# A change to a kernel

A Trainium2 kernel in Tile. Each change is traced through the code before it is run; then its result is given, and at the end why.

## The inputs

From the reference program:

~~~python
D_MODEL = 1024
BATCH = 1
SEQ = 256
DEPTH = 2
GRID_W = 64
CTX_LEN = 256
N_ATT_HEADS = 4
ATT_HEAD_DIM = 64
ATT_V_DIM = 2 * ATT_HEAD_DIM
QK_WIDTH = N_ATT_HEADS * 2 * ATT_HEAD_DIM
ATT_WIDTH = N_ATT_HEADS * ATT_V_DIM
CONV_WIDTH = D_MODEL // 4
CONV_WIDTH_K = 3
FOURIER_WIDTH = D_MODEL // 4
FOURIER_GROUPS = 4
FOURIER_GROUP_DIM = FOURIER_WIDTH // FOURIER_GROUPS
MIX_WIDTH = ATT_WIDTH + CONV_WIDTH + FOURIER_WIDTH
IN_WIDTH = 2 * QK_WIDTH + ATT_WIDTH + 3 * CONV_WIDTH + FOURIER_WIDTH
SPLITS = (QK_WIDTH, 2 * QK_WIDTH, 2 * QK_WIDTH + ATT_WIDTH,
          2 * QK_WIDTH + ATT_WIDTH + CONV_WIDTH,
          2 * QK_WIDTH + ATT_WIDTH + 2 * CONV_WIDTH,
          2 * QK_WIDTH + ATT_WIDTH + 3 * CONV_WIDTH)
D_FF = 4 * D_MODEL
Q_BLOCK = 128
ROPE_BASE = 10000.0
LN_EPS = 1e-5
RMS_EPS = 1e-5
DEEPNORM_ALPHA = (2 * DEPTH) ** 0.25
DEEPNORM_BETA = (8 * DEPTH) ** -0.25
EPS = 1e-6
MLA_HEADS = D_MODEL // 128
MLA_NOPE = 64
MLA_ROPE = 32
MLA_V = 64
def setup_inputs(seed=0):
    out = dict(first_inputs(seed))
    for name, value in second_inputs(seed + 1).items():
        if name != "x":
            out[name + "_2"] = value
    return out
def setup_inputs(seed=0):
    import zlib
    import numpy as np
    out = dict(_drawn_inputs(seed))
    spreads = {}
    factors = {'diff_lambda': 2.741,
     'subln_w': 8.0,
     'conv_b': 8.0,
     'ada_b_2': 2.877,
     'norm1_g_2': 4.324,
     'norm2_g_2': 3.803,
     'mla_q_norm_2': 8.0,
     'mla_w_uq_2': 2.79,
     'mla_kv_norm_2': 8.0,
     'mla_q_g_2': 8.0,
     'mla_k_g_2': 8.0,
     'cv_dw_b_2': 8.0,
     'cv_ln_g_2': 6.69,
     'cv_ln_b_2': 8.0,
     'rw_w2_2': 6.889,
     'rw_a2_2': 3.237,
     'rw_k_k_2': 5.409,
     'rw_k_a_2': 4.45,
     'rw_r_k_2': 3.6,
     'rw_gn_g_2': 8.0,
     'rw_gn_b_2': 8.0,
     'na_q_g_2': 8.0,
     'na_k_g_2': 8.0,
     'na_rpb_2': 8.0}
    for name, (base, spread) in spreads.items():
        noise = np.random.default_rng([zlib.crc32(name.encode()), seed]).standard_normal(out[name].shape)
        drawn = base * np.exp(spread * noise) if base else spread * noise
        out[name] = __import__('jax').numpy.asarray(drawn.astype(out[name].dtype))
    for name, factor in factors.items():
        out[name] = (out[name] * factor).astype(out[name].dtype)
    return out
~~~

## The kernel

This version passes the check below. Parts that the changes do not touch are left out, as marked.

~~~python
NF = 18
import math
from contextlib import ExitStack, contextmanager
import numpy as np
import concourse.bass as bass
import concourse.tile as tile
from concourse import mybir
F32 = mybir.dt.float32
F32R = mybir.dt.float32r
BF = mybir.dt.bfloat16
I32 = mybir.dt.int32
U32 = mybir.dt.uint32
AF = mybir.ActivationFunctionType
OP = mybir.AluOpType
AX = mybir.AxisListType
PSUM = bass.MemoryType.PSUM
D = 1024
# ... lines 18 to 20 left out
class Pack:
    def __init__(self):
        self.parts, self.at, self.n = [], {}, 0
    def add(self, name, a):
# ... lines 25 to 28 left out
        self.parts.append(full)
        self.n += a.shape[1]
    def array(self):
        return np.ascontiguousarray(np.concatenate(self.parts, 1))
class Packed:
    def __init__(self):
        self.parts, self.at, self.n = [], {}, 0
    def add(self, a, blocks, rows=None, where=()):
        rows = rows or a.shape[0]
        for r0 in range(0, a.shape[0], rows):
            for c0, w in blocks:
                z = a[r0:r0 + rows, c0:c0 + w].reshape(rows // 128, 128, w).transpose(1, 0, 2)
                self.at[(*where, r0, c0)] = (self.n, rows // 128, w)
                self.parts.append(z.reshape(-1))
                self.n += z.size
    def array(self):
        return np.ascontiguousarray(np.concatenate(self.parts))
# ... lines 46 to 58 left out
def lay_out(inp):
# ... lines 60 to 167 left out
    ss = -np.sin(2 * np.pi * (np.outer(tok, tok) % T) / T) / 16
    c1.add("dft_c", cs.reshape(2, 128, T).transpose(1, 0, 2).reshape(128, 512))
    c1.add("dft_s", ss.reshape(2, 128, T).transpose(1, 0, 2).reshape(128, 512))
# ... lines 171 to 196 left out
    for d, (st, inc) in enumerate((((s_ < t_), (s_ <= t_)), ((s_ > t_), (s_ >= t_)))):
        both = np.concatenate([-1.0 * st, inc], 1)
        both[64:] = np.concatenate([inc, -1.0 * st], 1)[64:]
        c3.add(f"gram{d}", np.concatenate([-1.0 * st, both], 1))
# ... lines 201 to 214 left out
class Kernel:
    def __init__(self, ctx, tc, a, cols, csts):
# ... lines 217 to 228 left out
        self.X = [None] * 4
        self.saved = self.dram.tile([2, 128, D], F32, name="saved")
# ... lines 231 to 233 left out
        self.small = ctx.enter_context(tc.tile_pool(name="small", bufs=4))
# ... lines 235 to 243 left out
    def dense(self, ring=3, slots=None, side=None):
        with ExitStack() as st:
            if slots is None:
                self.wp = st.enter_context(self.pool("wp"))
            else:
                ps = [st.enter_context(self.pool(f"ring{i}", side)) for i in range(len(slots))]
                self.slots = [ps[i] for i in slots]
            if slots is None:
                self.tmp = st.enter_context(self.pool("tmp"))
# ... lines 253 to 262 left out
    def pool(self, name, side=None):
        return self.tc.tile_pool(name=name, bufs=1, side=side, reuse_waits="tile")
    def open_x(self, tbs):
        self.xpool = ExitStack()
        p = self.xpool.enter_context(self.pool("xp", "right"))
        for tb in tbs:
            self.X[tb] = p.tile([128, D], F32, name=f"X{tb}")
# ... lines 270 to 301 left out
    def mod_split(self, h, l, src, scale, bias, which, he=None):
        nc = self.nc
        t = self.tmp.tile([128, 512], F32, name="tf", bufs=3)[:, :src.shape[1]]
# ... lines 305 to 327 left out
    def parts(self, src, le=None):
# ... lines 329 to 338 left out
    def by_features(self, src, ah, al, n, evac, halves=False, raw=None, le=None):
# ... lines 340 to 342 left out
        for part in (slice(n // 2, n), slice(0, n // 2)) if halves else (slice(0, n),):
            for f in range(0, w, 128):
                fw = min(128, w - f)
                if f not in ps:
                    ps[f] = self.psum(self.bank()), self.parts(raw[:, :, f:f + fw], le)
# ... lines 348 to 359 left out
    def by_pairs(self, src, ah, al, tbs, evac, ks=None):
        raw = self.load(src)
        kt, w = raw.shape[1], raw.shape[2]
        ws = [self.parts(raw[:, k0:min(k0 + 4, kt)]) for k0 in range(0, kt, 4)]
        for tp in tbs:
            ps = self.psum(self.bank())
            for i in range(2):
                ts = slice((tp * 2 + i) * 128, (tp * 2 + i + 1) * 128)
# ... lines 368 to 374 left out
            evac(tp, ps[:, :2 * w].rearrange("p (a b) -> p a b", a=2))
        self.fill(self.rate)
    def by_tokens(self, srcs, ah, al, tbs, evac, ks=None):
# ... lines 378 to 383 left out
        for n, (raw, k0, i) in enumerate(pairs):
            kn, w = min(2, raw.shape[1] - i), raw.shape[2]
            wh, wl = self.parts(raw[:, i:i + kn])
# ... lines 387 to 406 left out
    def rstd(self, var, eps, n=1, scale=1.0, out=None, eng=None):
        eng = eng or self.nc.vector
        s = self.small.tile([128, 32], F32, name="rstd", bufs=2)[:, :n] if out is None else out
        w = self.small.tile([128, 2, 32], F32, name="rsw", bufs=2)
        h, t = w[:, 0, :n], w[:, 1, :n]
        eng.tensor_scalar(h, var, -0.5 * scale, -0.5 * eps, OP.mult, OP.add)
        eng.tensor_scalar(s.bitcast(I32), h.bitcast(I32), -0.5, float(0x5f3759df - 2 ** 30 - 2 ** 22), OP.mult, OP.add)
        for _ in range(3):
            if n == 1:
                eng.tensor_scalar(t, s, s, h, OP.mult, OP.mult)
                eng.tensor_scalar(s, t, 1.5, s, OP.add, OP.mult)
            else:
                eng.tensor_tensor(t, s, s, OP.mult)
                eng.tensor_tensor(t, t, h, OP.mult)
                eng.scalar_tensor_tensor(s, t, 1.5, s, OP.add, OP.mult)
        return s
    def mods(self, w, l, b, cx, cc, name):
        m = dict(name=name, done=-1, limit=-1)
        m["row"] = [self.dram.tile([2, D], F32, name=f"modr{name}{i}") for i in range(2)]
        self.fillers.append((m, self.mods_steps(m, w[l], f"{b}{l}", cx, cc)))
        return m
    def mods_steps(self, m, w, b, cx, cc):
# ... lines 429 to 431 left out
        sl = self.small.tile([128, KT, 32], F32, name="sil", bufs=1)
# ... lines 433 to 437 left out
        for bank in range(3):
# ... lines 439 to 446 left out
            mr = self.small.tile([128, 512], F32, name="modrow", bufs=1)
            nc.scalar.copy(mr, ps)
            pt = self.psum()
            for s in range(4):
                self.transpose(pt[:, s * 128:(s + 1) * 128], mr[:, s * 128:(s + 1) * 128])
            v = pt.rearrange("p (s g r) -> p s g r", s=4, g=4)
            cs = slice(bank * 4, bank * 4 + 4)
            bias = self.cols[:, o + 16 * bank:o + 16 * bank + 16].rearrange("p (s g) -> p s g", s=4)
            c = m["col"][:, cs]
            nc.vector.tensor_tensor(c, v[:, :, :, 0:2], bias[:, :, :, None].to_broadcast([128, 4, 4, 2]), OP.add)
            nc.vector.tensor_scalar(m["col1"][:, cs], c, 1.0, None, OP.add)
            for sec, bk, g0 in ((0, 1, 0), (1, 2, 2)):
                if bk == bank:
                    gc = self.small.tile([128, 2, 2, 4], F32, name="gatec", bufs=1)
                    nc.vector.tensor_copy(gc, c[:, :, g0:g0 + 2].rearrange("p s g v -> p v g s"))
                    pt = self.psum()[:16, :128]
                    self.transpose(pt, gc.rearrange("p v g s -> p (v g s)"))
                    mr = self.small.tile([128, 512], F32, name="modrow", bufs=1)[:16, :128]
                    nc.scalar.copy(mr, pt)
                    nc.scalar.dma_start(m["row"][sec].rearrange("v (k f) -> (v k) f", f=128), mr)
            m["done"] = bank
            yield
    def mod_weights(self, src):
        if self.modpool:
            ws = [self.modpool() for _ in range(4)]
            for g, wt in enumerate(ws):
                self.nc.sync.dma_start(wt, src[:, g * 512:(g + 1) * 512])
            return ws
        wt = self.raw((1, 2048))[:, 0]
        self.last_load = self.nc.sync.dma_start(wt, src)
        return wt
    def fill(self, n=1):
        for _ in range(n):
            while self.fillers:
                m, steps = self.fillers[0]
                if m["name"] == "a0" and not self.between:
                    if self.nfill >= NF:
                        return
                    self.nfill += 1
                if m["done"] >= m["limit"] and m["done"] < 2:
                    return
                try:
                    next(steps)
                    break
                except StopIteration:
                    self.fillers.pop(0)
    def want(self, m, bank):
        m["limit"] = max(m["limit"], bank)
    def need(self, m, bank):
        self.want(m, bank)
        while m["done"] < bank:
            self.fill()
    def mcol(self, m, sec, kt, v, one=False):
        j = 2 * sec + kt // 4
        return m["col1" if one else "col"][:, (j // 4) * 4 + kt % 4, j % 4, v:v + 1]
    def row_in(self, src, out):
        return self.nc.scalar.dma_start(out, src[None, :].to_broadcast([out.shape[0], src.shape[0]]))
WBUFS = 4
HBUFS = 3
WIDE = ("pd", "pS", "pt", "pd", "pS")
BANKS = {"ps": 2, "pS": 2, "pt": 1, "pd": 2, "pm": 1}
AO = (0, 2, 3, 1)
WK = (6, 7, 4, 5, 0, 1, 2, 3)
WV = ((1, 0), (0,))
TB = {1: (0, 1), 2: (2, 3, 0, 1)}
FA, FW, FE = (0, 0), (1, 1), (0, 0)
BF = (4, 2, 4)
RM, LL = "pp", (0, 0, 0, 0)
NE = (0, 0, 1, 1)
class Block1(Kernel):
# ... lines 517 to 523 stand in the diff
        out = self.small.tile([128, 2], F32, name="bsd")
        es = dict(v=self.nc.vector, p=self.nc.gpsimd)
        return mv, [self.rstd(mv[:, i, 1:2], 1e-5, 1, out=out[:, i:i + 1], eng=es[RM[i]]) for i in range(2)]
    def normalize(self, tp):
        nc = self.nc
        mv, r = self.moments(tp)
        for i in range(2):
            x = self.X[2 * tp + i]
            if NE[2 * tp + i]:
                b = self.small.tile([128, 1], F32, name="bms")
                nc.gpsimd.tensor_scalar(b, mv[:, i, 0:1], -1.0, r[i], OP.mult, OP.mult)
                nc.scalar.activation(x, x, AF.Identity, scale=r[i], bias=b)
            else:
                nc.vector.tensor_scalar(x, x, mv[:, i, 0:1], r[i], OP.subtract, OP.mult)
    def last_norm(self, gb):
        nc = self.nc
        mv, r = self.moments(0)
        for i in range(2):
            nc.vector.scalar_tensor_tensor(self.X[i], self.X[i], mv[:, i, 0:1], gb[:, 0], OP.subtract, OP.mult)
        for i in range(2):
            nc.vector.scalar_tensor_tensor(self.X[i], self.X[i], r[i], gb[:, 1], OP.mult, OP.add)
    def gain_and_shift(self, tp, gb, eng):
        for i in range(2):
            x = self.X[2 * tp + i]
            eng.tensor_tensor(x, x, gb[:, 0], OP.mult)
            eng.tensor_tensor(x, x, gb[:, 1], OP.add)
    def by_kt(self, m, sec, v, one=False):
        j = 2 * sec
        b, g = j // 4, j % 4
        return m["col1" if one else "col"][:, b * 4:b * 4 + 4, g:g + 2, v].rearrange("p s g -> p g s")
    def affine(self, m, ng, sc, name):
        G = self.small.tile([128, 2, KT], F32, name=name, bufs=1)
        o, _ = self.col_at[ng]
        for v in range(2):
            self.nc.vector.tensor_tensor(G[:, v].rearrange("p (g s) -> p g s", g=2), self.by_kt(m, sc, v, True),
                                         self.cols[:, o:o + 8].rearrange("p (g s) -> p g s", g=2), OP.mult)
        return G
    def fold(self, m, sh, sc, ln):
        G, B = self.affine(m, f"{ln[0]}_g{ln[1]}", sc, "LG"), self.affine(m, f"{ln[0]}_b{ln[1]}", sc, "LB")
        for v in range(2):
            b = B[:, v].rearrange("p (g s) -> p g s", g=2)
            self.nc.vector.tensor_tensor(b, b, self.by_kt(m, sh, v), OP.add)
        return G, B
    def to_features(self, v, GB, h, l):
        G, B = GB
        vs = slice(v * 256, (v + 1) * 256)
        for k in range(0, KT, 2):
            ps = self.psum()
            for k2 in range(2):
                for i in range(2):
                    self.transpose(ps[:, k2 * 256 + i * 128:k2 * 256 + (i + 1) * 128],
                                   self.X[2 * v + i][:, (k + k2) * 128:(k + k2 + 1) * 128])
            for k2 in range(2):
                self.mod_split(h[:, k + k2, vs], l[:, k + k2, vs], ps[:, k2 * 256:(k2 + 1) * 256],
                               G[:, v, k + k2:k + k2 + 1], B[:, v, k + k2:k + k2 + 1], k2)
    def block1(self, mods):
        with self.pool("w4", "right") as self.fourth:
            self.need(mods[0], 0)
            for l in range(2):
                self.layer1(l, mods[l])
        self.fourth = None
    def layer1(self, l, m):
        nc, tc, a, tmp = self.nc, self.tc, self.a, self.tmp
        last = l == 1
        nt = 2 if last else 4
        tok, nv = nt * 128, nt // 2
        self.need(m, 0)
# ... lines 591 to 593 left out
        with ExitStack() as st:
            self.wide = "pd",
            self.mixer1(l, m, nt, st.enter_context(self.pool("att")))
        with ExitStack() as st:
# ... lines 598 to 600 left out
            self.mlp1(l, m, nt, st.enter_context(self.pool("mlp")))
    def mixer1(self, l, m, nt, at_pool):
        nc, tc, a, tmp, att = self.nc, self.tc, self.a, self.tmp, at_pool
# ... lines 604 to 611 left out
        ds_ = self.small.tile([128, 4], F32, name="dsum", bufs=1)
        nc.vector.tensor_reduce(ds_[:, 0:2], dp, AX.X, OP.add)
# ... lines 614 to 617 left out
        sub = self.small.tile([128, 1], F32, name="sub", bufs=1)
# ... lines 619 to 666 left out
        def attention(qb, kbs):
# ... lines 668 to 670 left out
            for h in range(4):
                rc = self.small.tile([128, 4], F32, name="rc")
                p = [att.tile([128, 512], F32, name="p", bufs=4) for _ in range(2)]
                for j in range(2):
# ... lines 675 to 677 left out
                    nc.vector.tensor_reduce(rc[:, j:j + 1], S[:, :nk * 128], AX.X, OP.max, negate=True)
                    nc.scalar.activation(p[j][:, :nk * 128], S[:, :nk * 128], AF.Exp, bias=rc[:, j:j + 1],
                                         accum_out=rc[:, 2 + j:3 + j])
# ... lines 681 to 693 left out
            ms = self.small.tile([128, 4], F32, name="ms")
            sq = tmp.tile([128, 512], F32, name="tf", bufs=3)
            nc.scalar.activation(sq, O, AF.Square)
            nc.vector.tensor_reduce(ms, sq.rearrange("p (h d) -> p h d", h=4), AX.X, OP.add)
            r = self.rstd(ms, 1e-5, 4, 1.0 / 128)
            o = tmp.tile([128, 512], F32, name="tf", bufs=3)
            nc.vector.tensor_tensor(o.rearrange("p (h d) -> p h d", h=4), O.rearrange("p (h d) -> p h d", h=4),
                                    r[:, :, None].to_broadcast([128, 4, 128]), OP.mult)
            pt = self.psum()
            for h in range(4):
                self.transpose(pt[:, h * 128:(h + 1) * 128], o[:, h * 128:(h + 1) * 128])
            nc.scalar.activation(mix[:, 0:4, qb * 128:(qb + 1) * 128], pt.rearrange("p (h d) -> p h d", h=4), AF.Copy,
                                 scale=sub)
        def conv(f, s, u, gb):
            ts = slice(s * T, (s + 1) * T)
            y = mix[:, 4 + f, ts]
            nc.vector.tensor_scalar(y, u[:, f, ts], self.col(f"convw{l}1", f), self.col(f"convb{l}", f), OP.mult, OP.add)
            for t, lo, hi in ((0, 1, T), (2, 0, T - 1)):
                nc.vector.scalar_tensor_tensor(y[:, lo:hi], u[:, f, s * T + lo + t - 1:s * T + hi + t - 1],
                                               self.col(f"convw{l}{t}", f), y[:, lo:hi], OP.mult, OP.add)
            nc.gpsimd.tensor_tensor(y, y, gb[:, f, ts], OP.mult)
        def fourier(f, s, fT):
            AB = att.tile([128, 2, 256], F32, name="ab", bufs=1)
            ps = self.psum()
            for i in range(2):
                self.mm(ps[:, i * 256:(i + 1) * 256], fT[:, f, s * T + i * 128:s * T + (i + 1) * 128],
                        self.c("dft_d"), True, True)
            nc.scalar.copy(AB, ps.rearrange("p (a b) -> p a b", a=2))
            ps = self.psum()
            n = 0
            for i in range(2):
                for w, nm in ((0, "dft_c"), (1, "dft_s")):
                    self.mm(ps[:, :T], AB[:, i, w * 128:(w + 1) * 128], self.c(nm)[:, i * T:(i + 1) * T], n == 0, n == 3)
                    n += 1
            nc.scalar.copy(mix[:, 6 + f, s * T:(s + 1) * T], ps[:, :T])
        def plain(c0):
            t = att.tile([128, 2, 512], F32, name="uf", bufs=2)
            self.by_features(W(c0), ahs, als, tok, lambda f, ps: nc.scalar.copy(t[:, f, :tok], ps[:, :tok]))
            return t
        def times_gc(f, ps):
            nc.vector.tensor_tensor(u[:, f, :tok], u[:, f, :tok], ps[:, :tok], OP.mult)
        order = AO if l == 0 else (0, 1)
        att_ = lambda n: attention(order[n], range(2, 4) if order[n] > 1 else range(4))
        att_(0)
        if l == 0:
            for i in range(2):
                for x, n in ((self.X[i], "x"), (self.X[2 + i], "ctx")):
                    tc.keep_in_program_order(nc.scalar.dma_start(x, a[n][i * 128:(i + 1) * 128]))
        fT = plain(2304)
        att_(1)
        for s in range(nv):
            for f in range(2):
                fourier(f, s, fT)
        if not last:
            att_(2)
        u = plain(1536)
        if not last:
            att_(3)
        self.by_features(W(2048), ahs, als, tok, times_gc)
        gb = plain(1792)
        for s in range(nv):
            for f in range(2):
                conv(f, s, u, gb)
        ah = tmp.tile([128, KT, 512], F32R, name="ah", bufs=1)
        al = tmp.tile([128, KT, 512], F32R, name="al", bufs=1)
        ahs, als = [ah[:, k] for k in range(KT)], [al[:, k] for k in range(KT)]
        for v in WV[last]:
            vs = slice(v * 256, (v + 1) * 256)
            for k in WK:
                self.split(ah[:, k, vs], al[:, k, vs], mix[:, k, vs], nc.gpsimd, nc.vector)
        self.fill(FA[last])
        self.rate = FW[last]
        self.need(m, 1)
# ... lines 767 to 773 stand in the diff
            self.residual(tb, j, t)
        self.wide = WIDE
        for j in range(2):
            cs = slice(j * 512, (j + 1) * 512)
            self.by_tokens(self.halves(a["w_out"], j * 512, l), ahs, als, TB[nv], evac, WK)
        self.fill(FE[last])
        self.rate = 1
    def residual(self, tb, j, t):
        nc = self.nc
        x = self.X[tb][:, j * 512:(j + 1) * 512]
        nc.vector.scalar_tensor_tensor(x, x, ALPHA, t, OP.mult, OP.add)
        nc.vector.bn_stats(self.stats[tb][:, j], x)
    def mlp1(self, l, m, nt, mlp):
        nc, tc, a, tmp = self.nc, self.tc, self.a, self.tmp
        tok, nv = nt * 128, nt // 2
        last = l == 1
        def rows(n):
            t = self.tmp.tile([128, 2, D], F32, name="gb", bufs=1)
            for i, k in enumerate(("_g", "_b")):
                tc.keep_in_program_order(self.row_in(a[n + k][l], t[:, i]))
            return t
        gb = rows("ln1")
        self.need(m, 2)
        GB = self.fold(m, 3, 4, ("ln1", l))
        ah = tmp.tile([128, KT, 512], F32R, name="ah", bufs=1)
        al = tmp.tile([128, KT, 512], F32R, name="al", bufs=1)
        ahs, als = [ah[:, k] for k in range(KT)], [al[:, k] for k in range(KT)]
        self.fill(BF[2 * l])
        for v in range(nv)[::-1]:
            self.normalize(v)
            self.to_features(v, GB, ah, al)
        for v in range(nv)[::-1]:
            self.gain_and_shift(v, gb, nc.gpsimd)
        self.ln2 = rows("ln2")
        G = mlp.tile([128, 2, D], F32, name="G")
        for v in range(nv):
            self.row_in(m["row"][1][v], G[:, v])
        acc = mlp.tile([128, 4, D], F32, name="acc", bufs=1)
        for c in range(4):
            hh, hl = [], []
            def act(f, ps):
                t = tmp.tile([128, 512], F32, name="tf", bufs=3)
                nc.scalar.activation(t[:, :tok], ps[:, :tok], AF.Relu)
                nc.vector.scalar_tensor_tensor(t[:, :tok], ps[:, :tok], 0.0, t[:, :tok], OP.max, OP.mult)
                h1 = mlp.tile([128, 512], F32R, name="hh", bufs=8)
                l1 = mlp.tile([128, 512], F32R, name="hl", bufs=8)
                self.split(h1[:, :tok], l1[:, :tok], t[:, :tok], nc.gpsimd, nc.vector)
                hh.append(h1)
                hl.append(l1)
            def add(tb, ps):
                ac = acc[:, tb, cs]
                if c == 0:
                    nc.scalar.copy(ac, ps)
                else:
                    nc.vector.tensor_tensor(ac, ps, ac, OP.add)
                if c == 3:
                    nc.vector.tensor_tensor(ac, ac, G[:, tb // 2, cs], OP.mult)
                    self.residual(tb, j, ac)
            for j in range(4):
                self.by_features(a["w_up"][l, 0, c * 1024 + j * 256], ahs, als, tok, act,
                                 c == j == 0 and nv == 2, None, nc.gpsimd if c == j == 0 and LL[2 * l] else None)
            if last and c == 3:
                self.even_begin()
            for j in range(2):
                cs = slice(j * 512, (j + 1) * 512)
                self.by_tokens(self.halves(a["w_down"], j * 512, l, first=c * 1024), hh, hl, TB[nv], add)
        for v in range(nv)[::-1] if not last else ():
# ... lines 841 to 850 left out
class Even(Block1):
    def rms_scaled(self, tb, out):
        nc = self.nc
        ss = self.small.tile([128, 1], F32, name="ss")
        nc.scalar.activation(out, self.X[tb], AF.Square, accum_out=ss)
        r = self.rstd(ss, 1e-6, 1, 1.0 / D, self.small.tile([128, 1], F32, name="xrs"))
        nc.vector.tensor_scalar(out, self.X[tb], r, None, OP.mult)
    def features(self, m, G, xn, ah, al, streams=(1, 0)):
        for s in streams:
            ss = slice(s * T, (s + 1) * T)
            for i in range(2):
                self.rms_scaled(2 * s + i, xn[s][:, i])
            for k in range(0, KT, 2):
# ... lines 864 to 868 left out
                for k2 in range(2):
                    self.mod_split(ah[:, k + k2, ss], al[:, k + k2, ss], ps[:, k2 * T:(k2 + 1) * T],
                                   G[:, s, k + k2:k + k2 + 1], self.mcol(m, 0, k + k2, s), k2)
    def head_norm(self, z, w, gain=None, eps=1e-6, r=None):
        nc = self.nc
        H = z.shape[1]
        ms = self.small.tile([128, 32], F32, name="hms", bufs=2)[:, :H]
        g = 512 // w // 4 * 4
        for h in range(0, H, g):
            sq = self.psum()[:, :g * w].rearrange("p (h d) -> p h d", h=g)
            nc.scalar.activation(sq, z[:, h:h + g], AF.Square)
            nc.vector.tensor_reduce(ms[:, h:h + g], sq, AX.X, OP.add)
        r_ = self.rstd(ms, eps, H, 1.0 / w, r)
# ... lines 882 to 894 left out
    def softmax_t(self, S, n, pool, scale=None, p=None):
        nc = self.nc
        rc = self.small.tile([128, 2], F32, name="rc")
        if p is None:
            p = pool.tile([128, 512], F32, name="p", tag=self.ptag[0], bufs=self.ptag[1])
        nc.vector.tensor_reduce(rc[:, 0:1], S[:, :n], AX.X, OP.max, negate=True)
        if scale is not None:
            nc.vector.tensor_tensor(rc[:, 0:1], rc[:, 0:1], scale, OP.mult)
        nc.scalar.activation(p[:, :n], S[:, :n], AF.Exp, bias=rc[:, 0:1], scale=1.0 if scale is None else scale,
                             accum_out=rc[:, 1:2])
# ... lines 905 to 910 left out
    def even_begin(self):
        nc, a, tmp, m = self.nc, self.a, self.tmp, self.m2[0]
# ... lines 913 to 918 left out
        xn = tmp.tile([128, 2, D], F32, name="xn1", bufs=1)
        self.features(m, self.eG, [None, xn], self.eh, self.el, [1])
    def even(self, m):
# ... lines 922 to 925 left out
        with ExitStack() as st:
            ev = self.ev = st.enter_context(self.pool("ev"))
            self.last_norm(self.ln2)
            self.features(m, self.eG, [self.tmp.tile([128, 2, D], F32, name="xn0", tag="gb", bufs=1)], self.eh, self.el, [0])
# ... lines 930 to 968 left out
            with self.later(CLATE, "ps"):
                at = ev.tile([16, T], F32, name="afft", tag="rope", bufs=1)
                self.rt[1] = self.choose(1, self.rx, at, (lambda n, dt: self.spare, "tf"), ("xh0", "xh1", "xl0", "xl1"))
            self.even_out(0, m)
            self.le = None
    def even_in(self, m):
        nc, a, ev, tmp = self.nc, self.a, self.ev, self.tmp
# ... lines 976 to 982 left out
        for c in range(2):
            sg = [tmp.tile([128, 512], F32, name="tf", bufs=3) for _ in range(2)]
# ... lines 985 to 1006 left out
        def latents(c0, k0, gain, g0, ms):
            def evac(f, ps):
                sq = tmp.tile([128, 512], F32, name="tf", bufs=3)
                nc.scalar.activation(sq, ps, AF.Square)
                t = tmp.tile([128, 512], F32, name="tf", bufs=3)
                nc.vector.tensor_scalar(t, ps, self.col(gain, g0 + f), None, OP.mult)
                self.split(lat_h[:, k0 + f], lat_l[:, k0 + f], t)
                for i in range(4):
                    self.mm(ms[:, 2 * i:2 * i + 2], sq[:, i * 128:(i + 1) * 128], one, g0 + f + i == 0, True)
            self.by_features(W(c0), ahs, als, 512, evac)
        def mean_root(ms, n):
            r = self.small.tile([128, 4], F32, name=f"lr{n}", bufs=1)
            return self.rstd(ms.rearrange("p (i t) -> p i t", t=2)[:, :, 0], 1e-6, 4, 1.0 / n, r)
        ms = self.psum()[:, :8]
        latents(384, 0, "kvnorm", 0, ms)
        rk = mean_root(ms, 256)
# ... lines 1023 to 1030 left out
        kt = tmp.tile([128, 512], F32, name="tf", bufs=3)[:64]
# ... lines 1032 to 1038 left out
        ms = self.psum()[:, :8]
        latents(0, 2, "qnorm", 0, ms)
        latents(256, 4, "qnorm", 2, ms)
        rq = mean_root(ms, 384)
# ... lines 1043 to 1054 left out
        flat = lambda z, tp: z[:, 2 * tp:2 * tp + 2].rearrange("p t h d -> p (t h) d")
        for tp in (1, 0):
            for i in range(2 * tp, 2 * tp + 2):
                nc.gpsimd.tensor_copy(K[:, i, :, 64:96], KR[:, i, None].to_broadcast([128, 8, 32]))
            self.head_norm(flat(K, tp), 96)
# ... lines 1060 to 1066 left out
        for tp in (1, 0):
            self.head_norm(flat(Q, tp), 96, r=self.er[:, 2 * tp:2 * tp + 2].rearrange("p t h -> p (t h)"))
# ... lines 1069 to 1073 left out
    def even_heads(self):
# ... lines 1075 to 1079 left out
        for h in range(8):
            qk = []
            for w in range(2):
# ... lines 1083 to 1086 left out
                for s in (1, 0):
                    ss = slice(s * T, (s + 1) * T)
                    if (s, w) in QC:
                        nc.vector.tensor_scalar(t[:, ss], ps[:96, ss], self.eg[:, s, w:w + 1], None, OP.mult)
                    else:
                        nc.scalar.activation(t[:, ss], ps[:96, ss], AF.Copy, scale=self.eg[:, s, w:w + 1])
# ... lines 1093 to 1125 left out
    def even_mix(self, s):
        nc, a, ev, tmp = self.nc, self.a, self.ev, self.tmp
# ... lines 1128 to 1134 left out
        for i in range(2):
            ps = self.psum(EP_)
            for f in range(4):
                self.transpose(ps[:, f * 128:(f + 1) * 128], CO[:, f, i * 128:(i + 1) * 128])
            st6 = self.small.tile([128, 6], F32, name="cst6")
            nc.vector.bn_stats(st6, ps)
            mv = self.small.tile([128, 2], F32, name="bmv")
            nc.vector.bn_aggr(mv, st6)
            r = self.rstd(mv[:, 1:2], 1e-6)
            nc.vector.tensor_scalar(cn[:, i], ps, mv[:, 0:1], r, OP.subtract, OP.mult)
        for f in range(0, 4, 2):
            ps = self.psum(EP_)
            for f2 in range(2):
                for i in range(2):
                    self.transpose(ps[:, f2 * T + i * 128:f2 * T + (i + 1) * 128], cn[:, i, (f + f2) * 128:(f + f2 + 1) * 128])
            for f2 in range(2):
                nc.scalar.activation(mix[:, 4 + f + f2], ps[:, f2 * T:(f2 + 1) * T], AF.Silu,
                                     scale=self.col("cvg", f + f2), bias=self.col("cvb", f + f2))
        (ph, th), (pl, tl) = ((ev, "lath"), (ev, "cv")) if s else ((tmp, "ah"), (tmp, "al"))
        h = ph.tile([128, KT, T], F32R, name=th, bufs=1)
        l = pl.tile([128, KT, T], F32R, name=tl, bufs=1)
        for k in (4, 6, 0, 2):
            self.split(h[:, k:k + 2], l[:, k:k + 2], mix[:, k:k + 2], nc.gpsimd, nc.vector)
        self.act[s] = h, l
    def add_gated(self, g, gv, v, j, ps):
        nc = self.nc
        cs = slice(j * 256, (j + 1) * 256)
        t = self.tmp.tile([128, 2, 256], F32, name="tf", bufs=3)
        nc.vector.tensor_tensor(t, ps, g[:, gv, None, cs].to_broadcast([128, 2, 256]), OP.mult)
        for i in range(2):
            x = self.X[v * 2 + i][:, cs]
            nc.vector.tensor_tensor(x, x, t[:, i], OP.add)
    def gated_add(self, m, which, W, ahs, als, v, g):
        nc = self.nc
        self.row_in(m["row"][which][v], g[:, 0])
        def evac(tb, ps):
            cs = slice(j * 512, (j + 1) * 512)
            t = self.tmp.tile([128, 512], F32, name="tf", bufs=3)
            nc.vector.tensor_tensor(t, ps, g[:, 0, cs], OP.mult)
            x = self.X[v * 2 + tb][:, cs]
            nc.vector.tensor_tensor(x, x, t, OP.add)
            self.route_block(2 * v + tb, j)
        for j in range(2):
            self.by_tokens(self.halves(W, j * 512), ahs, als, range(2), evac)
EXTRA = 13
CLATE = 1000
class Moe(Even):
    RING = ((0, 5, 6, 7, 4, 3, 11, 12, 13, 1, 2, 8, 9, 10), range(17))
    SIDE = ("right", None)
    def routing(self, i, m, nv):
        nc, a, pool = self.nc, self.a, self.tmp
        self.need(m, 2)
        q = self.rt = dict(n=0, parts=4, G=self.affine(m, f"n2g{i}", 4, "G2"))
        rt = pool.tile([128, 8, 16], F32, name="router", bufs=1)
        nc.scalar.dma_start(rt, a["router"][:, i * 128:(i + 1) * 128].rearrange("p (k e) -> p k e", k=8))
        q["GR"] = pool.tile([128, 2, 8, 16], F32, name="gr", bufs=1)
        sr = pool.tile([128, 8, 16], F32, name="sr", bufs=1)
        s = self.small.tile([128, 2, 16], F32, name="srs", bufs=1)
        on = pool.tile([128, 128], F32, name="on", bufs=1)
        nc.gpsimd.memset(on, 1.0)
        q["one"] = self.small.tile([16, 128], F32R, name="one", bufs=1)
        nc.gpsimd.tensor_copy(q["one"], on[:16])
        for v in range(nv):
            nc.gpsimd.tensor_tensor(q["GR"][:, v], rt, q["G"][:, v, :, None].to_broadcast([128, 8, 16]), OP.mult)
            sh = m["col"][:, 4:8, 2:4, v].rearrange("p s g -> p g s")[:, :, :, None].to_broadcast([128, 2, 4, 16])
            nc.vector.tensor_tensor(sr.rearrange("p (g s) e -> p g s e", g=2), rt.rearrange("p (g s) e -> p g s e", g=2),
                                    sh, OP.mult)
            nc.vector.tensor_reduce(s[:, v], sr.rearrange("p k e -> p e k"), AX.X, OP.add)
        q["c"] = self.small.tile([128, 2, 16], F32, name="lgc", bufs=1)
# ... lines 1204 to 1210 stand in the diff
        t = self.tmp.tile([128, 2, 2, 128], F32, name="tf", bufs=3)
        ps = self.psum()
        p4 = ps.rearrange("p (k i t) -> p k i t", k=2, i=2)
        for i in range(2):
            x = self.X[2 * tp + i]
            for k in range(2):
                self.transpose(p4[:, k, i], x[:, (2 * j + k) * 128:(2 * j + k + 1) * 128])
        nc.scalar.copy(t, p4)
        for i in range(2):
            tb = 2 * tp + i
            for k in range(2):
# ... lines 1222 to 1235 stand in the diff
        for k in range(4):
# ... lines 1237 to 1250 stand in the diff
        nc.vector.tensor_tensor(l3, l3, q["c"][:, v, None, :].to_broadcast([128, 2, 16]), OP.add)
        mx = self.small.tile([128, 2, 2], F32, name="lmx")
        af = p.tile([128, 2, 16], F32, name="aff")
        nc.vector.tensor_reduce(mx[:, :, 0], l3, AX.X, OP.max)
        nc.vector.tensor_tensor(af, l3, mx[:, :, 0:1].to_broadcast([128, 2, 16]), OP.subtract)
        ex = nc.scalar.activation(af, af, AF.Exp)
        nc.vector.tensor_reduce(mx[:, :, 1], af, AX.X, OP.add)
        nc.vector.reciprocal(mx[:, :, 1], mx[:, :, 1])
        nc.vector.tensor_tensor(af, af, mx[:, :, 1:2].to_broadcast([128, 2, 16]), OP.mult)
        pt = self.psum()
        for j in range(2):
            self.transpose(pt[:16, j * 128:(j + 1) * 128], af[:, j])
        nc.vector.tensor_copy(at, pt[:16, :T])
        iv = p.tile([16, 2, 32], F32, name="iv")
        ix = p.tile([16, 32], U32, name="ix")
        for r in range(4):
            s8 = slice(8 * r, 8 * r + 8)
            nc.vector.max(iv[:, 1, s8], at)
            nc.vector.max_index(ix[:, s8], iv[:, 1, s8], at)
            if r < 3:
                nc.vector.match_replace(at, iv[:, 1, s8], at, -1.0)
        nc.vector.tensor_copy(iv[:, 0], ix)
        xh, xl = ([p.tile([128, D], F32R, name="xn", tag=z, bufs=1) for z in tags[i:i + 2]] for i in (0, 2))
        with self.tc.issue_after(ex.ins):
            for i in range(2):
                for cs in (slice(0, 512), slice(512, 1024)):
                    t = scr[0]("xt", F32)
                    nc.scalar.activation(t, self.X[2 * v + i][:, cs], AF.Copy, scale=rs[:, i:i + 1])
                    self.split(xh[i][:, cs], xl[i][:, cs], t, None, nc.gpsimd)
        if scr[1] == "tf":
            dg = self.tmp.tile([128, 512], F32R, name="dg", tag="tf", bufs=3)
        else:
            dg = scr[0]("dg", F32R)
        dg = dg[:16].rearrange("p (e s) -> p e s", e=16)
        nc.vector.tensor_tensor(dg, iv[:, 0, None, :].to_broadcast([16, 16, 32]),
                                self.c("mask16", 16)[:, :16, None].to_broadcast([16, 16, 32]), OP.mult)
        ps = self.psum()
        self.mm(ps, q["one"], dg.rearrange("p e s -> p (e s)"), True, True)
        oh = p.tile([128, 2, 512], F32R, name="oh", bufs=ohs)
        for j in range(2):
            nc.vector.tensor_scalar(oh[:, j], ps, self.c("tokcol")[:, j:j + 1], None, OP.is_equal)
        return iv, oh, xh, xl
    def moe(self, i, m, nv):
        nc, tc, a = self.nc, self.tc, self.a
        nt = 2 * nv
        R = 16 * nv
        E = 4 // nv
        M = 32 * nv
        q = self.rt
        G = q["G"]
        with self.dense(slots=self.RING[i], side=self.SIDE[i]), ExitStack() as st:
            self.turn, self.loads = -1, 0
            mo = st.enter_context(self.pool("moe"))
            banks = {"ps": 2, "pu": 4, "pd": 2}
            if i:
                self.banks(banks)
            xs = [mo.tile([128, KT, 8, M], F32, name="xs0")]
            self.extra = {}
            if i:
                n = 64 * M // 2048
                w = mo.tile([128, n, 2048], F32, name="wx", tag="xs1")
                self.extra = {EXTRA + j: w[:, j] for j in range(n)}
            else:
                xs.append(mo.tile([128, KT, 8, M], F32, name="xs1"))
            def dispatch(c, v):
                _, oh, xh, xl = q[v]
# ... lines 1317 to 1352 left out
            def rest():
# ... lines 1354 to 1357 left out
                gate = p.tile([128, D], F32, name="g2", tag=tag, bufs=1)
# ... lines 1359 to 1373 left out
    def experts(self, i, g, E, M, nt, mo, xs, ivc, gate, rest):
# ... lines 1375 to 1398 left out
        hid = room([128, D], "hid")
# ... lines 1400 to 1409 left out
        ys = room([128, D], "ys")
# ... lines 1411 to 1417 left out
        for tb in range(nt):
# ... lines 1419 to 1434 left out
class Odd(Moe):
    def odd(self, m):
        nc, tc, a = self.nc, self.tc, self.a
        with ExitStack() as st:
            od = self.od = st.enter_context(self.pool("od"))
# ... lines 1440 to 1454 left out
            with self.dense(2), ExitStack() as s2:
# ... lines 1456 to 1462 left out
                g = out.tile([128, 1, D], F32, name="gate")
                ah = out.tile([128, 4, T], F32R, name="ah")
                al = out.tile([128, 4, T], F32R, name="al")
                with self.later(EP, "pg"):
                    ws = [self.parts(raw[0][:, :, :256], nc.gpsimd)]
# ... lines 1468 to 1474 left out
                for j in range(4):
                    w = ws[j] if j < 2 else self.parts(raw[1][:, :, (j - 2) * 256:(j - 1) * 256])
# ... lines 1477 to 1487 left out
    def odd_in(self, m, od):
        nc, a = self.nc, self.a
        W = lambda c0: a["od_w_in_2"][0, c0]
        with self.dense():
# ... lines 1492 to 1498 left out
            self.features(m, G, [od.tile([128, 2, D], F32, name=n, bufs=1) for n in ("nk", "nv")], ah, al)
# ... lines 1500 to 1538 left out
            self.tri = self.small.tile([128, 512], F32, name="modrow", bufs=1)
            nc.scalar.dma_start(self.tri, a["tri"])
            self.rates = [self.low_rank(0, tmp, "tf", 3, "ps")]
# ... lines 1542 to 1544 left out
            gain = self.small.tile([128, 1], F32, name="nag", bufs=1)
            nc.vector.tensor_scalar(gain, self.col("nag", 0), self.col("nag", 1), 0.125, OP.mult, OP.mult)
            for c0, n, dT in NO:
# ... lines 1548 to 1552 left out
                for j in range(2):
                    z = tmp.tile([128, 4, 256], F32, name="nz", bufs=2)[:, :n]
                    self.by_pairs(W(c0 + j * 256), ahs, als, range(n // 2),
                                   lambda tp, ps: nc.scalar.copy(z[:, tp * 2:tp * 2 + 2], ps))
# ... lines 1557 to 1562 left out
    def lengths(self):
# ... lines 1564 to 1567 left out
        ss = self.psum()
        for b in range(4):
            nc.vector.tensor_scalar(kk[:, b], self.k[:, b], self.col("k_k", b), None, OP.mult)
            sq = self.tmp.tile([128, 512], F32, name="tf", bufs=3)
            nc.scalar.activation(sq, kk[:, b], AF.Square)
            self.mm(ss[:8], hd[:, b], sq, b == 0, b == 3)
        rs = self.tmp.tile([128, 512], F32, name="tf", bufs=3)[:8]
        nc.vector.tensor_scalar(rs, ss[:8], 1e-12, None, OP.add)
        nc.vector.reciprocal(rs, rs)
        nc.scalar.activation(rs, rs, AF.Sqrt)
        for b in range(4):
            ps = self.psum()
            self.mm(ps, un[:, b * 128:(b + 1) * 128], rs, True, True)
# ... lines 1581 to 1589 left out
        for tb in range(4):
# ... lines 1591 to 1622 left out
    def rwkv(self, od, core, m):
# ... lines 1624 to 1626 left out
        ik = self.small.tile([128, 4], F32, name="ik", bufs=1)
        o, _ = self.col_at["k_a"]
        nc.vector.tensor_scalar(ik, self.cols[:, o:o + 4], -1.0, 1.0, OP.mult, OP.add)
        st = [{"LX": core.tile([128, 2, 32, 32], F32, name="fsx", bufs=1)}, {}]
        for d in range(2):
            st[d]["Lc"] = core.tile([128, 2, 4, 2, 64], F32, name=f"Lc{d}")
# ... lines 1633 to 1637 left out
        def begin(d):
            S = st[d]
# ... lines 1640 to 1649 left out
        def decays(d, b):
            S = st[d]
# ... lines 1652 to 1685 left out
        def gram(z, d, b, th):
            n, pg = 2 - th, pair()
            for i in range(2):
                for hf in range(2):
                    c = 4 * th + 2 * i + hf
                    w = slice(c * 128, c * 128 + 128) if n == 2 else slice(c * 64 + 256, c * 64 + 320)
                    for hh in range(2):
                        hr = slice(64 * hh, 64 * hh + 64)
                        self.mm(pg[64 * hf:64 * hf + 64, hh, i * n * 64:(i + 1) * n * 64], z[hr, c * 64:c * 64 + 64],
                                st[d]["AR"][hr, b, w], i == 0, i == 1)
# ... lines 1696 to 1698 left out
        def within(d, b):
            for th in range(2):
                p, mask = gram(st[d][b][0], d, b, th)
                L = st[d]["Lc"][:, :, b] if th else st[d]["gr"][:, :, b]
                nc.vector.tensor_tensor(L.rearrange("p t h c -> p h t c"), p, mask, OP.mult)
        def spill(d, b):
            S = st[d]
# ... lines 1706 to 1744 left out
        def gather(d):
            Lx, Lc = st[d]["gr"], st[d]["Lc"]
# ... lines 1747 to 1754 left out
            LM = od.tile([128, 2, 32, 32], F32, name="sgs", bufs=1) if d else st[0]["LX"]
            LM, X = LM[:, 0], LM[:, 1]
            nc.sync.dma_start(LM, scr[0].rearrange("q u s t -> (q u) s t"))
            st[d].update(scr=scr, LM=LM, X=X)
        def substitute(d):
            LM, X, scr = st[d]["LM"], st[d]["X"], st[d]["scr"]
# ... lines 1761 to 1774 left out
        def complete(d):
            Lx, Lc, scr = st[d]["gr"], st[d]["Lc"], st[d]["scr"]
# ... lines 1777 to 1852 left out
        bon = self.small.tile([128, 2, 8], F32, name="bon", bufs=1)
# ... lines 1854 to 1856 left out
        for tb in range(2):
            sq = core.tile([128, 8, 64], F32, name="sq", tag="t2", bufs=T2)
            nc.vector.tensor_tensor(sq, heads(V[:, tb]), bc(bon[:, tb]), OP.mult)
            nc.vector.tensor_tensor(heads(NKV[:, tb]), heads(NKV[:, tb]), sq, OP.add)
# ... lines 1861 to 1864 left out
        for d in range(2):
            st[d]["S"] = SS[:, d]
            nc.gpsimd.memset(st[d]["S"], 0.0)
        order = [[4, 5, 6, 7, 0, 1, 2, 3], [7, 6, 5, 4, 3, 2, 1, 0]]
        mv = {}
        for j in range(8):
            for d in range(2):
# ... lines 1872 to 1874 left out
                z = st[d]
                Sx = z["S"]
                tile_ = lambda n: core.tile([128, 512], F32, name=n, tag="t2", bufs=T2)
                if j % 2 == 0:
                    mv[d] = tile_("mv")
                    nc.sync.dma_start(mv[d], z["sp"][tb, :, 2])
# ... lines 1881 to 1889 left out
                Z, ps = mv[d], None
                if j:
# ... lines 1892 to 1899 left out
                    nc.vector.tensor_tensor(Z[hr], mv[d][hr], ps[hr], OP.subtract)
# ... lines 1901 to 1946 left out
        for tb in range(2):
            y = heads(NKV[:, tb])
            mu = self.small.tile([128, 2, 8], F32, name="gmu")
            nc.vector.tensor_reduce(mu[:, 0], y, AX.X, OP.add)
            nc.vector.tensor_scalar(mu[:, 0], mu[:, 0], 1.0 / 64, None, OP.mult)
            nc.vector.tensor_tensor(y, y, bc(mu[:, 0]), OP.subtract)
            sq = core.tile([128, 8, 64], F32, name="sq", tag="t2", bufs=T2)
            nc.scalar.activation(sq, y, AF.Square)
            nc.vector.tensor_reduce(mu[:, 1], sq, AX.X, OP.add)
            rr = self.rstd(mu[:, 1], 64e-5, 8, 1.0 / 64)
# ... lines 1957 to 1988 left out
def kernel(**inputs):
# ... lines 1990 to 1999 left out
    with tile.TileContext(nc, schedule_with_timeline_sim=True) as tc:
        with ExitStack() as st:
            Whole(st, tc, aps, cols, csts).whole(out[0])
    r = _run(nc, [ins], core_ids=[0])
    return r.results[0]["out_0"]
~~~

## The check

Each version is built for the chip and then run in the instruction-level simulator with its race detector on. The run must end, and the outputs must be finite and agree with the reference within bounds. A version can fail by a data race, a semaphore race, a deadlock, NaN or inf, wrong values, a read of memory that it has not written, or a refusal by the build. The simulator fills memory that was never written with NaN and refuses most reads of bytes that still belong to an earlier tile. Tile gives a tile its slot at its first write; tiles of one tag take their slots in the order in which the code first writes them, while other ready work may be reordered; a deadlock over slots is found when the kernel is built. The race detector takes semaphore waits and drains, with what follows from them, as order. Queue order serves between TensorE's matmuls and transposes, except in the row-tile case below; on another engine it does not order a compute instruction's write after an earlier compute instruction's read, whatever the distance. It also counts as data races, when nothing orders them, two engines on one PSUM bank and 32-partition quadrant, reads included; two matmuls from different row tiles of one tiling mode into one bank and quadrant; and two Pool instructions in which different Q7 cores both read or both write the same 16 partitions, the cores being counted from each operand's start partition. A wait on an engine's compute instruction covers its earlier compute instructions. Most reads of SBUF or PSUM bytes last written under another tensor's name are refused, padding included.

## Change 1, to the kernel above

~~~diff
--- before.py
+++ after.py
@@ -517,7 +517,7 @@
     def moments(self, tp):
         mv = self.small.tile([128, 2, 2], F32, name="bmv")
         for i in range(2):
-            self.nc.vector.bn_aggr(mv[:, i], self.stats[2 * tp + i])
+            self.nc.vector.bn_aggr(mv[:, i], self.stats[2 * tp + i][:, :2])
         if RM == "v2":
             r = self.rstd(mv[:, :, 1], 1e-5, 2)
             return mv, [r[:, i:i + 1] for i in range(2)]
@@ -767,7 +767,7 @@
         G = att.tile([128, 2, D], F32, name="qk", bufs=1)
         for v in range(nv):
             self.row_in(m["row"][0][v], G[:, v])
-        self.stats = [self.small.tile([128, 2, 6], F32, name=f"bst{tb}", bufs=1) for tb in range(4)]
+        self.stats = [self.small.tile([128, 4, 6], F32, name=f"bst{tb}", bufs=1) for tb in range(4)]
         def evac(tb, ps):
             t = tmp.tile([128, 512], F32, name="tf", bufs=3)
             nc.vector.tensor_tensor(t, ps, G[:, tb // 2, cs], OP.mult)
@@ -1204,7 +1204,7 @@
         ps = self.psum()
         self.mm(ps[:, :nv * 16], on, s[:, :nv], True, True)
         nc.vector.tensor_copy(q["c"][:, :nv], ps[:, :nv * 16].rearrange("p (v e) -> p v e", e=16))
-        q["ss"] = self.small.tile([128, 4, 4], F32, name="xss", bufs=1)
+        q["st"] = [self.small.tile([128, 4, 6], F32, name=f"bst{tb}", bufs=1) for tb in range(4)]
         q["lg"] = self.psum(self.modtag)
     def route(self, tp, j):
         nc, q = self.nc, self.rt
@@ -1222,14 +1222,13 @@
                 self.mm(q["lg"][:, tb * 16:(tb + 1) * 16], t[:, k, i], q["GR"][:, tp, 2 * j + k],
                         q["n"] == 0, j == 3 and k == 1)
                 q["n"] += 1
-            sq = self.tmp.tile([128, 512], F32, name="tf", bufs=3)
-            nc.scalar.activation(sq[:, :256], self.X[tb][:, j * 256:(j + 1) * 256], AF.Square,
-                                 accum_out=q["ss"][:, tb, j:j + 1])
+            nc.vector.bn_stats(q["st"][tb][:, j], self.X[tb][:, j * 256:(j + 1) * 256])
     def route_block(self, tb, j):
         nc, q = self.nc, self.rt
         t = self.tmp.tile([128, 4, 128], F32, name="tf", bufs=3)
         ps = self.psum()
         x = self.X[tb][:, j * 512:(j + 1) * 512]
+        nc.vector.bn_stats(q["st"][tb][:, j], x)
         for k in range(4):
             self.transpose(ps[:, k * 128:(k + 1) * 128], x[:, k * 128:(k + 1) * 128])
         nc.scalar.copy(t, ps.rearrange("p (k t) -> p k t", k=4))
@@ -1237,14 +1236,16 @@
             self.mm(q["lg"][:, tb * 16:(tb + 1) * 16], t[:, k], q["GR"][:, tb // 2, 4 * j + k],
                     q["n"] == 0, j == 1 and k == 3)
             q["n"] += 1
-        sq = self.tmp.tile([128, 512], F32, name="tf", bufs=3)
-        nc.scalar.activation(sq, x, AF.Square, accum_out=q["ss"][:, tb, j:j + 1])
         q["parts"] = 2
     def choose(self, v, p, at, scr, tags, ohs=1):
         nc, q = self.nc, self.rt
         ms = self.small.tile([128, 2], F32, name="xms", bufs=1)
-        nc.vector.tensor_reduce(ms, q["ss"][:, 2 * v:2 * v + 2, :q["parts"]], AX.X, OP.add)
-        rs = self.rstd(ms, 1e-6, 2, 1.0 / D, self.small.tile([128, 2], F32, name=f"xrs{v}", bufs=1))
+        mv = self.small.tile([128, 2, 2], F32, name="xmv", bufs=1)
+        for i in range(2):
+            nc.vector.bn_aggr(mv[:, i], q["st"][2 * v + i][:, :q["parts"]])
+        nc.vector.tensor_tensor(ms, mv[:, :, 0], mv[:, :, 0], OP.mult)
+        nc.vector.tensor_tensor(ms, ms, mv[:, :, 1], OP.add)
+        rs = self.rstd(ms, 1e-6, 2, 1.0, self.small.tile([128, 2], F32, name=f"xrs{v}", bufs=1))
         l3 = p.tile([128, 2, 16], F32, name="lgs")
         nc.vector.tensor_tensor(l3, q["lg"][:, 32 * v:32 * v + 32].rearrange("p (t e) -> p t e", e=16),
                                 rs[:, :, None].to_broadcast([128, 2, 16]), OP.mult)
~~~

### Trace

1. The hunks in order.
- Hunk 1, `moments`: `bn_aggr` reads `self.stats[2 * tp + i][:, :2]` in place of the whole tile.
- Hunk 2, `mixer1`: tiles `bst0` to `bst3` in pool `small`, `bufs=1`, grow from [128, 2, 6] to [128, 4, 6].
- Hunk 3, `routing`: `q["ss"]` (tag `xss`) is replaced by four tiles `q["st"]` under the same tags `bst0` to `bst3`.
- Hunk 4, `route`: the ScalarE Square into a `tf` tile becomes a VectorE `bn_stats` on 256 columns of `X[tb]`.
- Hunk 5, `route_block`: a `bn_stats` on 512 columns is added at the top.
- Hunk 6, `route_block`: the Square and its `tf` tile go. In `choose`, a new tile `xmv`, two `bn_aggr`, two `tensor_tensor`, and the `rstd` scale moves from `1.0 / D` to `1.0`.

2. Hunks 1 and 2, written bytes. Does `moments` read unwritten rows? `residual` writes `self.stats[tb][:, j]` for j in `range(2)`, in both the `w_out` loop and the `w_down` loop at `c == 3`. Rows 2 and 3 stay unwritten. The slice `[:, :2]` covers 12 contiguous floats, exactly rows 0 and 1. In layer 1, `TB[1] = (0, 1)`, so only `bst0` and `bst1` are written, and `normalize(0)` and `last_norm` read only those two. Any reader in lines 841 to 850 is left out; `moments` is the only printed reader.

3. Space. Before padding, each `bst` tile grows from 48 to 96 bytes per partition, `xmv` adds 16 bytes and `xss` frees 64. The growth is small and no sum is formed.

4. Hunk 3, the shared tags. Each tag has one slot. Can a new tile need its slot while the old tile still has a reader that depends on it? The tiles take the slot at their first write, not at the `tile()` call in `routing`. The sequence per tag:
- Layer 0 statistics: `bst0` to `bst3`, finished before layer 1 rewrites them.
- Layer 1 statistics: `bst0` and `bst1`, written again at `c == 3` of `mlp1`, after `even_begin()`, and last read by `self.last_norm(self.ln2)` at the start of `even`.
- Layer 1 `bst2` and `bst3` are declared but never written with `nv` = 1, as in the passing declaration.
- `q["st"]` of `routing(0)`: first written in `route` or `route_block`.

The risk is a write to the new `bst0` before `last_norm` reads the old one. `even_begin` only calls `features` on stream 1, which uses `rms_scaled` and touches no `bst` tile. Routing statistics of `X[0]` and `X[1]` are taken after the residual add of the even mixer, whose input comes from `features(..., [0])`, which follows `last_norm`. The dataflow therefore places the old tile's last read ahead of the new tile's first write.

5. The second routing call. `routing(1)` makes new tiles under the same tags. The readers of the first set are the `bn_aggr` calls in `choose`, which serve the first `moe`. The writers of the second set read `X` after the odd mixer, which depends on that `moe`. The old `xss` tile had the same one-slot reuse between the two calls. No cycle forms. `self.stats` and `q["st"]` are separate Python references, so `moments` still reads the layer 1 tiles.

6. Hunk 4, indices in `route`. The transposes read columns `(2 * j + k) * 128`, and the stop flag is `j == 3 and k == 1`, so j runs 0 to 3. j = 0 covers columns 0:256 into row 0; j = 2 covers 512:768 into row 2; j = 3 covers 768:1024 into row 3, the last row of [128, 4, 6]. The output is [128, 6], the shape used by `st6` in `even_mix`. With `parts=4`, `choose` reads rows 0 to 3, all written under the new tile. Input and output are fp32 in SBUF on all 128 partitions, legal for VectorE.

7. Hunks 5 and 6, indices in `route_block`. `gated_add` calls `self.route_block(2 * v + tb, j)` with j in 0 and 1, 512 columns each, the same width `residual` hands to `bn_stats`. Rows 0 and 1 are written and `q["parts"] = 2` limits the read to them. Could one routing mix the two functions with a wrong `parts`? The old `tensor_reduce` read `:q["parts"]` of `q["ss"]` for blocks `2 * v` and `2 * v + 1` with the same [tb, j] writes. Each new write sits at the same call with the same index, so the set read equals the set written wherever it did before. The callers of `route` are left out.

8. The arithmetic in `choose`. Old value: sum of squares over 1024 columns times `1.0 / D`, the mean square. New value: `bn_aggr` gives mean in `mv[:, i, 0]` and variance in `mv[:, i, 1]`, as `normalize` uses them. `ms` = mean² + variance. This equals the mean square when the variance divides by the count. The layer norm in `moments` feeds that same field to `rstd` with scale 1.0 and matches the reference. Groups are of equal size, 4 × 256 or 2 × 512. Does `bn_aggr` combine four groups? The Trainium skill does not say; the printed code shows one group (6 floats) and two groups (12 floats), and the new operand is 24 contiguous floats of the same records. Both terms are non-negative, so nothing cancels and `rstd` receives a positive argument. The scale 1.0 is right since the division is already done. The logits feed a top-32 choice, and an fp32 rounding change in `rs` moves it only on a near tie.

9. Ordering of the added instructions. In `gated_add`, `nc.vector.tensor_tensor(x, x, t, OP.add)` is followed at once by `bn_stats` on the same `x`. The Trainium skill, "VectorE: DVE Perf Modes", warns that a same-engine read after write needs a semaphore. These are pool tiles outside any `tile_critical`, so Tile tracks the write of `X[tb]` and places the wait. The chain `bn_stats`, `bn_aggr`, `ms` product, `ms` sum, `rstd` runs through tracked tiles in the same way. `xmv` has `bufs=1`: the second `choose` call writes a new tile only after the first is released by its two `tensor_tensor` readers, which depend on nothing later. All two-input operations start at partition 0. No new instruction touches PSUM.

10. The removed blocks. The Squares carried a ScalarE read of `X` and one `tf` allocation each. No manual wait goes with them; `tc.issue_after(ex.ins)` refers to the Exp, which remains. Fewer `tf` tiles only lower the demand on the three slots, since slots come from a free pool. `q["ss"]` has no remaining printed reader.

11. Weighing. No printed line yields a race, an unwritten read or a wrong value. The riskiest new access is the first `bn_stats` into the single slot of `bst0` and `bst1` shared with the layer 1 statistics; `self.last_norm(self.ln2)` ahead of `features(..., [0])` in `even` closes it. A build deadlock from changed scheduling and the four-group `bn_aggr` are the residual possibilities. The forecast is a pass.

Verdict before the run: it passes the check (chance of passing: 82 in 100).

### Result

The version passed the check. It also gave the right result on a Trainium2 chip.

## Why change 1 passed

A near version read memory that it had not written, or went out of bounds:

~~~text
RuntimeError: Attempt to read data for sbuf tensor bst2_1587 (id: 218) accessed memory that's partially uninitialized
~~~

From that version to this one:

~~~diff
--- before.py
+++ after.py
@@ -518,5 +518,5 @@
         mv = self.small.tile([128, 2, 2], F32, name="bmv")
         for i in range(2):
-            self.nc.vector.bn_aggr(mv[:, i], self.stats[2 * tp + i])
+            self.nc.vector.bn_aggr(mv[:, i], self.stats[2 * tp + i][:, :2])
         if RM == "v2":
             r = self.rstd(mv[:, :, 1], 1e-5, 2)
~~~

The place most likely to break is the widened statistics tile. `mixer1` now declares `bst0` to `bst3` as [128, 4, 6], while `residual` still writes `self.stats[tb][:, j]` only for j = 0 and 1. That is 12 of 24 floats per partition; rows 2 and 3 are never written under these tiles. The line `bn_aggr(mv[:, i], self.stats[2 * tp + i][:, :2])` in `moments` limits the read to the written rows.

The near version passed the whole tile to `bn_aggr`. In layer 0 `nv` is 2, and `for v in range(nv)[::-1]` calls `self.normalize(1)` first, so the first tile read is `self.stats[2]`. That matches the tensor in the message, `bst2_1587`, "partially uninitialized". The kernel before the change read the whole tile safely because it was [128, 2, 6], all of it written.

The deciding rule comes from the message and the check: most reads, this `bn_aggr` included, must cover only bytes written under that tile's name. In `choose`, the slice `[:, :q["parts"]]` does the same job: 4 rows after `route`, 2 after `route_block`. The factor `1.0 / D` is dropped because mean² plus variance is already the mean square. The near version on a chip: not run.

The trace in hindsight. Step 2 decided it: rows 2 and 3 unwritten, closed by `[:, :2]`. Step 1 miscounts: the diff prints five hunks, not six, since its hunks 4 and 5 are one. 

Step 2 left lines 841 to 850 unread. Step 4 rested on the left-out parts of `even_begin` and `even` for where `route_block` is first called. Steps 5 and 7 rested on left-out callers of `routing`, `route` and `choose`. Step 8 inferred the meaning of the variance field from `moments`, and step 10's claim about `tf` slots was an inference about the scheduler.

The result settles the open doubts: the build found no slot deadlock on the shared `bst` tags, and the outputs were right, on the chip as well. That covers the four-group `bn_aggr` provided `route` is called, and its callers are not printed.

To carry over. When a tile is widened so that a second user can share its tag, list every reader that takes the whole tile and compare its range with the indices the old writers fill.
